# Output-projection stage: earlier start after attention, matmul order of the last weight pair, and placement of the group variance, modulation columns and activation-table load

A Trainium2 kernel in raw Bass, reviewed for correctness before it was run.

## The reference

~~~python
import math
import jax, jax.numpy as jnp
from jax import lax
import numpy as np
D_MODEL = 2048
BATCH = 1
SEQ = 256
DEPTH = 1
SB_HEADS = 8
SB_HEAD_DIM = 128
SB_WIDTH = SB_HEADS * SB_HEAD_DIM
MLA_HEADS = 8
MLA_NOPE_DIM = 128
MLA_ROPE_DIM = 64
MLA_V_DIM = 128
MLA_Q_RANK = 512
MLA_KV_RANK = 256
MLA_WIDTH = MLA_HEADS * MLA_V_DIM
MLA_QK_DIM = MLA_NOPE_DIM + MLA_ROPE_DIM
MIX_WIDTH = SB_WIDTH + MLA_WIDTH
ROPE_THETA = 10000.0
Q_BLOCK = 128
IN_PROJ_WIDTH = 3 * SB_WIDTH + MLA_Q_RANK + MLA_KV_RANK + MLA_ROPE_DIM
IN_SPLITS = [SB_WIDTH, 2 * SB_WIDTH, 3 * SB_WIDTH, 3 * SB_WIDTH + MLA_Q_RANK,
             3 * SB_WIDTH + MLA_Q_RANK + MLA_KV_RANK]
PEER_HEADS = 8
PEER_N_KEYS = 128
PEER_N_EXPERTS = PEER_N_KEYS * PEER_N_KEYS
PEER_QUERY_DIM = 256
PEER_HALF = PEER_QUERY_DIM // 2
PEER_TOPK = 16
PEER_CHUNK = 128
NORM_EPS = 1e-6
kernel_name = "hymba_sba_mla_peer_adaln_block"
def rmsnorm(x, g):
    xf = x.astype(jnp.float32)
    y = xf * lax.rsqrt(jnp.mean(xf * xf, axis=-1, keepdims=True) + NORM_EPS)
    return (y * g.astype(jnp.float32)).astype(x.dtype)
def rope_tables(positions, dtype):
    inv_freq = ROPE_THETA ** (-jnp.arange(0, MLA_ROPE_DIM, 2, dtype=jnp.float32) / MLA_ROPE_DIM)
    ang = positions.astype(jnp.float32)[..., None] * inv_freq
    return jnp.cos(ang).astype(dtype), jnp.sin(ang).astype(dtype)
def apply_rope(x, cos, sin):
    half = x.shape[-1] // 2
    x1, x2 = x[..., :half], x[..., half:]
    return jnp.concatenate([x1 * cos - x2 * sin, x2 * cos + x1 * sin], axis=-1)
def stick_breaking_attention(q, k, v):
    seq = q.shape[1]
    scale = SB_HEAD_DIM ** -0.5
    outs = []
    for blk in range(seq // Q_BLOCK):
        start = blk * Q_BLOCK
        end = start + Q_BLOCK
        z = jnp.einsum('bqhd,bkhd->bhqk', q[:, start:end], k[:, :end]).astype(jnp.float32) * scale
        t_idx = start + jnp.arange(Q_BLOCK)[:, None]
        s_idx = jnp.arange(end)[None, :]
        mask = s_idx < t_idx
        log_one_minus = jnp.where(mask, jax.nn.log_sigmoid(-z), 0.0)
        between = lax.cumsum(log_one_minus, axis=3, reverse=True) - log_one_minus
        weights = jnp.where(mask, jnp.exp(jax.nn.log_sigmoid(z) + between), 0.0)
        outs.append(jnp.einsum('bhqk,bkhd->bqhd', weights.astype(v.dtype), v[:, :end]))
    return jnp.concatenate(outs, axis=1)
def mla_attention(q_nope, q_pe, k_nope, k_pe, v):
    seq = q_nope.shape[1]
    scale = MLA_QK_DIM ** -0.5
    outs = []
    for blk in range(seq // Q_BLOCK):
        start = blk * Q_BLOCK
        end = start + Q_BLOCK
        s = (jnp.einsum('bqhd,bkhd->bhqk', q_nope[:, start:end], k_nope[:, :end])
             + jnp.einsum('bqhr,bkr->bhqk', q_pe[:, start:end], k_pe[:, :end]))
        s = s.astype(jnp.float32) * scale
        t_idx = start + jnp.arange(Q_BLOCK)[:, None]
        s_idx = jnp.arange(end)[None, :]
        s = jnp.where(s_idx <= t_idx, s, -jnp.inf)
        p = jax.nn.softmax(s, axis=-1)
        outs.append(jnp.einsum('bhqk,bkhd->bqhd', p.astype(v.dtype), v[:, :end]))
    return jnp.concatenate(outs, axis=1)
def peer_ffn(h, w_q, keys1, keys2, u_tab, v_tab):
    b, s, d = h.shape
    q = jnp.einsum('bsd,dq->bsq', h, w_q).reshape(b, s, PEER_HEADS, 2, PEER_HALF)
    s1 = jnp.einsum('bshq,hnq->bshn', q[..., 0, :], keys1)
    s2 = jnp.einsum('bshq,hnq->bshn', q[..., 1, :], keys2)
    v1, i1 = lax.top_k(s1, PEER_TOPK)
    v2, i2 = lax.top_k(s2, PEER_TOPK)
    cand = (v1[..., :, None] + v2[..., None, :]).reshape(b, s, PEER_HEADS, PEER_TOPK * PEER_TOPK)
    cand_idx = (i1[..., :, None] * PEER_N_KEYS + i2[..., None, :]).reshape(b, s, PEER_HEADS, PEER_TOPK * PEER_TOPK)
    best, pos = lax.top_k(cand, PEER_TOPK)
    expert_idx = jnp.take_along_axis(cand_idx, pos, axis=-1)
    gates = jax.nn.softmax(best.astype(jnp.float32), axis=-1).astype(h.dtype)
    n_blk = (b * s) // PEER_CHUNK
    hc = h.reshape(n_blk, PEER_CHUNK, d)
    ic = expert_idx.reshape(n_blk, PEER_CHUNK, PEER_HEADS, PEER_TOPK)
    gc = gates.reshape(n_blk, PEER_CHUNK, PEER_HEADS, PEER_TOPK)
    def block_fn(args):
        hx, ix, gx = args
        u = jnp.take(u_tab, ix, axis=0)
        act = jax.nn.gelu(jnp.einsum('chkd,cd->chk', u, hx), approximate=False)
        vv = jnp.take(v_tab, ix, axis=0)
        return jnp.einsum('chk,chkd->cd', gx * act, vv)
    y = lax.map(block_fn, (hc, ic, gc))
    return y.reshape(b, s, d)
def setup_inputs(seed: int = 0) -> dict:
    key = jax.random.key(seed)
    ks = jax.random.split(key, 24)
    f32 = jnp.float32
    D = D_MODEL
    def nrm(k, shape, scale):
        return jax.random.normal(k, shape, f32) * scale
    def gain(k, shape):
        return 1.0 + 0.02 * jax.random.normal(k, shape, f32)
    offset = jax.random.randint(ks[2], (BATCH, 1), 0, 1024, dtype=jnp.int32)
    positions = (offset + jnp.arange(SEQ, dtype=jnp.int32)[None, :]).astype(jnp.int32)
    return {
        "x": nrm(ks[0], (BATCH, SEQ, D), 1.0),
        "c": nrm(ks[1], (BATCH, D), 1.0),
        "positions": positions,
        "w_ada": nrm(ks[3], (DEPTH, D, 6 * D), D ** -0.5),
        "b_ada": nrm(ks[4], (DEPTH, 6 * D), 0.02),
        "norm1_g": gain(ks[5], (DEPTH, D)),
        "w_in": nrm(ks[6], (DEPTH, D, IN_PROJ_WIDTH), D ** -0.5),
        "mla_q_norm_g": gain(ks[7], (DEPTH, MLA_Q_RANK)),
        "w_uq": nrm(ks[8], (DEPTH, MLA_Q_RANK, MLA_HEADS * MLA_QK_DIM), MLA_Q_RANK ** -0.5),
        "mla_kv_norm_g": gain(ks[9], (DEPTH, MLA_KV_RANK)),
        "w_ukv": nrm(ks[10], (DEPTH, MLA_KV_RANK, MLA_HEADS * (MLA_NOPE_DIM + MLA_V_DIM)), MLA_KV_RANK ** -0.5),
        "out_norm_sba_g": gain(ks[11], (DEPTH, SB_WIDTH)),
        "out_norm_mla_g": gain(ks[12], (DEPTH, MLA_WIDTH)),
        "w_o": nrm(ks[13], (DEPTH, MIX_WIDTH, D), MIX_WIDTH ** -0.5),
        "norm2_g": gain(ks[14], (DEPTH, D)),
        "w_peer_q": nrm(ks[15], (DEPTH, D, PEER_HEADS * PEER_QUERY_DIM), D ** -0.5),
        "peer_keys1": nrm(ks[16], (DEPTH, PEER_HEADS, PEER_N_KEYS, PEER_HALF), PEER_HALF ** -0.5),
        "peer_keys2": nrm(ks[17], (DEPTH, PEER_HEADS, PEER_N_KEYS, PEER_HALF), PEER_HALF ** -0.5),
        "peer_u": nrm(ks[18], (DEPTH, PEER_N_EXPERTS, D), D ** -0.5),
        "peer_v": nrm(ks[19], (DEPTH, PEER_N_EXPERTS, D), PEER_HEADS ** -0.5),
        "final_norm_g": gain(ks[20], (D,)),
    }
def reference(x, c, positions, w_ada, b_ada, norm1_g, w_in, mla_q_norm_g, w_uq, mla_kv_norm_g, w_ukv,
              out_norm_sba_g, out_norm_mla_g, w_o, norm2_g, w_peer_q, peer_keys1, peer_keys2,
              peer_u, peer_v, final_norm_g):
    b, s, d = x.shape
    cos, sin = rope_tables(positions, x.dtype)
    c_act = jax.nn.silu(c)
    for l in range(DEPTH):
        mod = (c_act @ w_ada[l] + b_ada[l])[:, None, :]
        sh1, sc1, g1, sh2, sc2, g2 = jnp.split(mod, 6, axis=-1)
        h = rmsnorm(x, norm1_g[l]) * (1.0 + sc1) + sh1
        proj = h @ w_in[l]
        sq, sk, sv, cq, ckv, kr = jnp.split(proj, IN_SPLITS, axis=-1)
        sb_out = stick_breaking_attention(
            sq.reshape(b, s, SB_HEADS, SB_HEAD_DIM),
            sk.reshape(b, s, SB_HEADS, SB_HEAD_DIM),
            sv.reshape(b, s, SB_HEADS, SB_HEAD_DIM)).reshape(b, s, SB_WIDTH)
        q = (rmsnorm(cq, mla_q_norm_g[l]) @ w_uq[l]).reshape(b, s, MLA_HEADS, MLA_QK_DIM)
        q_nope = q[..., :MLA_NOPE_DIM]
        q_pe = apply_rope(q[..., MLA_NOPE_DIM:], cos[:, :, None, :], sin[:, :, None, :])
        kv = (rmsnorm(ckv, mla_kv_norm_g[l]) @ w_ukv[l]).reshape(b, s, MLA_HEADS, MLA_NOPE_DIM + MLA_V_DIM)
        k_nope = kv[..., :MLA_NOPE_DIM]
        v_mla = kv[..., MLA_NOPE_DIM:]
        k_pe = apply_rope(kr, cos, sin)
        mla_out = mla_attention(q_nope, q_pe, k_nope, k_pe, v_mla).reshape(b, s, MLA_WIDTH)
        mixed = jnp.concatenate([rmsnorm(sb_out, out_norm_sba_g[l]),
                                 rmsnorm(mla_out, out_norm_mla_g[l])], axis=-1) @ w_o[l]
        x = x + g1 * mixed
        h2 = rmsnorm(x, norm2_g[l]) * (1.0 + sc2) + sh2
        x = x + g2 * peer_ffn(h2, w_peer_q[l], peer_keys1[l], peer_keys2[l], peer_u[l], peer_v[l])
    return rmsnorm(x, final_norm_g)
_drawn_inputs = setup_inputs
def setup_inputs(seed=0):
    import zlib
    import numpy as np
    out = dict(_drawn_inputs(seed))
    spreads = {}
    factors = {'norm1_g': 3.943,
     'mla_q_norm_g': 8.0,
     'mla_kv_norm_g': 4.349,
     'out_norm_sba_g': 14.246,
     'out_norm_mla_g': 14.623,
     'norm2_g': 10.403,
     'final_norm_g': 8.47}
    for name, (base, spread) in spreads.items():
        noise = np.random.default_rng([zlib.crc32(name.encode()), seed]).standard_normal(out[name].shape)
        drawn = base * np.exp(spread * noise) if base else spread * noise
        out[name] = __import__('jax').numpy.asarray(drawn.astype(out[name].dtype))
    for name, factor in factors.items():
        out[name] = (out[name] * factor).astype(out[name].dtype)
    return out
~~~

## The kernel before

This version passed the check below.

Parts that the change does not touch are left out, as marked.

~~~python
import math
from contextlib import ExitStack
import numpy as np
import concourse.bass as bass
from concourse import mybir
ALU = mybir.AluOpType
ACT = mybir.ActivationFunctionType
AX = mybir.AxisListType
F32 = mybir.dt.float32
F32R = mybir.dt.float32r
I32 = mybir.dt.int32
U32 = mybir.dt.uint32
P = 128
D = 2048
KC = D // P
T = 256
TT = T // P
H = 8
QR, KVR, ROPE, HALF = 512, 256, 64, 32
NK = 128
TOPK = 16
SB_SCALE = 128 ** -0.5
MLA_SCALE = 192 ** -0.5
EPS = 1e-6
NEG = -1e30
NTILES = NK
SLOTS = TT * H * TOPK
KB = 1024
def build(nc, x, c, positions, w_ada, b_ada, norm1_g, w_in, mla_q_norm_g, w_uq, mla_kv_norm_g,
# ... lines 30 to 32 left out
    nc_sem = lambda name: ctx.enter_context(nc.semaphore(name))
    BASE = 16512
    A, B, C, E = BASE, BASE + 128 * KB, BASE + 172 * KB, BASE + 196 * KB
# ... lines 36 to 130 left out
    ps = nc.alloc_psum_tensor("ps", [P, 8, 512], F32)
    filled = [nc_sem(f"bank{b}_filled") for b in range(8)]
    emptied = [nc_sem(f"bank{b}_emptied") for b in range(8)]
    unit, used = {}, [0] * 8
    def plan(names, banks):
        for k, name in enumerate(names):
            b = banks[k % len(banks)]
# ... lines 138 to 150 left out
    def empty(ins, name):
        ins.then_inc(emptied[unit[name][0]], 1)
    def copied(eng, name):
        b, o = unit[name]
        eng.wait_ge(emptied[b], o + 1)
    class Steps:
# ... lines 157 to 162 left out
        def wait(self, eng, n=None):
            eng.wait_ge(self.sem, self.n if n is None else n)
    vec_steps, act_steps, pool_steps = Steps("vector_steps"), Steps("scalar_steps"), Steps("gpsimd_steps")
    ada_view = w_ada[0].rearrange("(kc p) n -> p kc n", p=P)
# ... lines 167 to 178 left out
    def load(eng, name, half, *pieces, whole=False):
        slot, n = item[name]
        if n:
            eng.wait_ge(*ring_read[slot][n - 1][1 if whole else half])
        for dst, src in pieces:
            eng.dma_start(dst, src).then_inc(ring_loaded[slot][half], 16)
# ... lines 185 to 190 left out
    KH = KC // 2
    EARLY = 2 * KC
    ada_late_loaded = [nc_sem(f"ada_late{b}_loaded") for b in range(3)]
    ada_last_loaded = [nc_sem(f"ada_last{b}_loaded") for b in range(3)]
    LAST_PIECES = 6 * KC - 3
# ... lines 196 to 236 left out
    IN_ITEMS = [("cq", 3 * n_in, 512), ("ckv", 3 * n_in + QR, KVR + ROPE),
                ("q0", 0, 512), ("q1", 512, 512), ("k0", n_in, 512), ("k1", n_in + 512, 512),
                ("v0", 2 * n_in, 512), ("v1", 2 * n_in + 512, 512)]
    OPENING = ("cq", "ckv", "q0")
# ... lines 241 to 252 left out
    PAIRS = KC // 2
    def halves_read(high_read, n, last):
        return (high_read, PAIRS * n + PAIRS // 2 + 1), unit_read(last)
    const_ready, vec_loaded, x_loaded, pos_loaded = map(nc_sem, ("const_ready", "vec_loaded", "x_loaded", "pos_loaded"))
# ... lines 257 to 286 left out
    VA = [(norm1_g, 0, 16), (norm2_g, 16, 16), (b_ada, 32, 96)]
    VB = [(c, 0, 16), (mla_q_norm_g, 16, 4), (mla_kv_norm_g, 20, 2), (out_norm_sba_g, 22, 8), (out_norm_mla_g, 30, 8), (final_norm_g.unsqueeze(0), 38, 16)]
# ... lines 289 to 299 left out
    class Pair:
        def __init__(self, name, c, m, high, width=512):
            self.c, self.name, self.m, self.width = c, name, m, width
            self.slot = item[name][0]
# ... lines 304 to 307 left out
        def chunks(self, columns):
            return columns.rearrange("p (k n) -> p k n", k=2)[:, :, 0:self.width]
        def of(self, part, k, lo=0, n=None):
            return part[:, k, lo:self.width if n is None else lo + n]
        def make_high(self, act, made, read):
            if self.m % (PAIRS // 2) == 0:
                loaded(act, self.name, self.m // (PAIRS // 2))
            if self.c >= self.depth:
                act.wait_ge(read, self.c - self.depth + 1)
            nc.scalar.copy(self.high, self.whole).then_inc(made, 1)
        def make_low(self, dve, high_made, done):
            dve.wait_ge(high_made, self.c + 1)
            nc.vector.tensor_tensor(self.low, self.whole, self.high.bitcast(F32), ALU.subtract).then_inc(done, 1)
    def contract(half, lhs, rhs, kc):
        for k in range(kc):
# ... lines 323 to 362 left out
    WIDTH = {name: width for name, _, width in IN_ITEMS}
    COL = {name: col for name, col, _ in IN_ITEMS}
    ADA_IN, ADA_OUT = 71, 86
    ada_after = {c: (37 + (c - 4) * 11 // 18, 37 + (c - 3) * 11 // 18) for c in range(4, 22)}
    ada_after.update({c: (48 + (c - 25) * 11 // 15, 48 + (c - 24) * 11 // 15) for c in range(25, 40)})
    JOBS = 2 * H
# ... lines 369 to 372 left out
    SCALED, DECAY, WEIGHT = 0, 1, 2
    PROB, PROBT = 0, 1
# ... lines 375 to 394 left out
    QJOBS = TT * H
    HALF_SLOTS = SLOTS // TT
    BY_VECTOR = tuple(SLOTS - TOPK + k for k in (1, 3, 5, 8, 10, 13))
# ... lines 398 to 404 left out
    LAST = SLOTS - len(u_rows)
# ... lines 406 to 417 left out
    def mark_used(ins, n):
        ins.then_inc(last_used if n >= LAST else v_used[n % len(v_rows)], 1)
    by_tensor = [n for n in range(SLOTS) if n not in BY_VECTOR]
    with nc.Block() as block:
# ... lines 422 to 555 left out
        def _(pe):
# ... lines 557 to 647 left out
            w = group(pe, "w_uq", H * 192, QR // P)
            copied(pe, "cqT0")
            copied(pe, "cqT1")
            for u in range(4):
                bank = take(pe, f"uq{u}")
# ... lines 653 to 663 left out
            w = group(pe, "w_ukv", 2 * n_in, KVR // P)
            copied(pe, "ckvT")
            for u in range(4):
                bank = take(pe, f"kn{u}")
# ... lines 668 to 687 left out
            def scores(j):
                if j < 2:
                    copied(pe, ("k1_1", "qpeT1")[j])
                h, bank = j // 2, take(pe, f"z{j}")
                if j % 2 == 0:
                    nc.tensor.matmul(bank[:, 0:T], sbk[:, h, 0:P], sbq[:, h, :], start=True, stop=True)
                    ins = nc.tensor.matmul(bank[:, T:T + P], sbk[:, h, P:T], sbq[:, h, P:T], start=True, stop=True)
                else:
                    for i in range(TT):
                        o = bank[:, P * i:P * i + P * (i + 1)]
# ... lines 698 to 701 left out
            def middle(j):
                k, bank = (j // 2) % 2, take(pe, f"r{j}")
                if j % 2 == 0:
# ... lines 705 to 708 left out
                    ins = nc.tensor.matmul(bank[:, T:T + P], tri[:, :], d[:, T:T + P], start=True, stop=True)
                else:
                    pe.wait_ge(probs_ready, j // 2 + 1)
                    for b in range(3):
                        ins = nc.tensor.transpose(bank[:, P * b:P * b + P], ma[k][:, PROB, P * b:P * b + P], ident[:, :])
                fill(ins, f"r{j}")
            def values(j):
                h, k = j // 2, (j // 2) % 2
                if j % 2 == 0:
                    pe.wait_ge(weights_ready, h + 1)
                    w, val = za[k][:, WEIGHT, :], sbv
                else:
                    copied(pe, f"r{j}")
                    w, val = ma[k][:, PROBT, :], vm
                bank = take(pe, f"o{j}")
# ... lines 724 to 726 left out
            def squares(j):
                pe.wait_ge(squares_ready, j + 1)
                for t in range(TT):
                    o = TT * (j % 2) + t
                    ins = nc.tensor.matmul(ps[:, 6, o:o + 1], sq[:, j % 2, P * t:P * t + P], ones[:, 0:1],
                                           start=(j == 0 and t == 0), stop=(j >= JOBS - 2), skip_group_check=True)
                ins.then_inc(squares_summed, 1)
            pe.wait_ge(emptied[6], before_retrieval[6])
            for k in range(JOBS + 6):
                for stage, j in steps(k, (0, scores), (6, squares), (4, values), (2, middle)):
                    stage(j)
            def gate_rows():
                for g in range(4):
                    bank = take(pe, f"gb{g}")
                    for q in range(4):
                        col = modc[:, G1 + 4 * g + q:G1 + 4 * g + q + 1]
                        ins = nc.tensor.matmul(bank[:, P * q:P * q + P], col.broadcast_to([P, P]), ident[:, :], start=True, stop=True)
                    fill(ins, f"gb{g}")
            def key_rows(u):
                if u == 0:
                    pe.wait_ge(keys_loaded, 32)
                bank = take(pe, f"kT{u}")
                for q in range(4):
                    ins = nc.tensor.transpose(bank[:, P * q:P * q + P], knat[:, u // 2, 4 * (u % 2) + q, :], ident[:, :])
                fill(ins, f"kT{u}")
            for n in range(4):
                for m in range(PAIRS):
                    w = Pair(f"w_o{n}", PAIRS * n + m, m, wo_high)
                    g = m // (PAIRS // 2)
                    if m % (PAIRS // 2) == 0:
                        banks = [take(pe, f"w{n}_{g}_{t}") for t in range(TT)]
                    if n == 0:
                        pe.wait_ge(mix_low, 2 * m + 2)
                    pe.wait_ge(w_low, w.c + 1)
                    for part, mine in ((w.high, (mix_high_part, mix_low_part)), (w.low, (mix_high_part,))):
                        for k in range(2):
                            h = 2 * m + k
                            for mixed in mine:
                                first = h % H == 0 and part is w.high and mixed is mix_high_part
                                last = h % H == H - 1 and part is w.low
                                for t in range(TT):
                                    ins = nc.tensor.matmul(banks[t], mixed[:, h, P * t:P * t + P], w.of(part, k),
                                                           start=first, stop=last)
                                    if last:
                                        fill(ins, f"w{n}_{g}_{t}")
                        if part is w.high:
                            ins.then_inc(w_high_read, 1)
                    if n == 0 and m == 1:
                        gate_rows()
                    if n == 2 and m == 5:
                        ada_cols(4)
                    if n == 3 and m >= 6:
                        key_rows(2 * m - 12)
                        key_rows(2 * m - 11)
            for u in range(8):
                pe.wait_ge(xs2_act, 1 + u // 4)
                pe.wait_ge(xs2_vec, 1 + u // 4)
                bank = take(pe, f"h2T{u}")
                for k in range(2):
                    for t in range(TT):
                        ins = nc.tensor.transpose(bank[:, T * k + P * t:T * k + P * t + P],
                                                  xs2[:, t, P * (2 * u + k):P * (2 * u + k) + P], ident[:, :])
                fill(ins, f"h2T{u}")
            for u in range(4):
                copied(pe, f"kT{u}")
            def score(u):
                copied(pe, f"p{u}")
                bank = take(pe, f"sc{u}")
                for s in range(2):
                    for t in range(TT):
                        ins = nc.tensor.matmul(bank[:, P * (2 * s + t):P * (2 * s + t) + P], pq[:, u % 2, s, P * t:P * t + P],
# ... lines 798 to 805 left out
            for u in range(H):
                name, bank = f"w_pq{u // 2}", take(pe, f"p{u}")
                for m in range(PAIRS):
                    if u == 0:
                        copied(pe, f"h2T{m}")
                    if u % 2 == 0 and m % (PAIRS // 2) == 0:
                        loaded(pe, name, m // (PAIRS // 2))
                    for k in range(2):
                        ch = 2 * m + k
                        for s in range(2):
                            lo = 512 * ch + P * (2 * (u % 2) + s)
                            ins = nc.tensor.matmul(bank[:, T * s:T * s + T], ring[item[name][0]][:, lo:lo + P], h2T[:, ch, :],
                                                   start=(ch == 0 and s == 0), stop=(ch == KC - 1), skip_group_check=True)
                    if u % 2 and m == PAIRS // 2 - 1:
                        ins.then_inc(q_half_read, 1)
                    if u > 1 and m == 0:
# ... lines 822 to 840 left out
            def row_products(n, buf, i):
                for c in range(4):
                    if n == 0:
                        copied(pe, f"g2b{c}")
                    if n == HALF_SLOTS:
                        pe.wait_ge(y_taken, c + 1)
                    last = n % HALF_SLOTS == HALF_SLOTS - 1
                    ins = nc.tensor.matmul(ps[:, c, :], diag[i % len(diag)][:, :], buf[:, 512 * c:512 * c + 512],
                                           start=(n % HALF_SLOTS == 0), stop=last)
                    if last and c < 3:
                        ins.then_inc(summed, 1)
                mark_used(ins, n)
# ... lines 853 to 867 left out
            ROUND = len(v_rows)
# ... lines 869 to 880 left out
        def _(act):
            copied(act, "vecB")
            nc.scalar.activation(cact[:, :], vcB[:, 0:KC], ACT.Exp, scale=-1.0).then_inc(silu_exp, 1)
            act.wait_ge(x_loaded, 16)
            scrap = ps[:, 2:6, :].rearrange("p b n -> p (b n)")
            for t in range(TT):
                ins = nc.scalar.activation(scrap, xs[:, t, :], ACT.Square, accum_out=st[:, t:t + 1])
# ... lines 888 to 903 left out
            def heads_out(name, i):
                dst, h = (sbq if name[0] == "q" else sbk), 4 * int(name[1]) + 2 * i
                empty(nc.scalar.copy(dst[:, h:h + 2, :].rearrange("p h t -> p (h t)"), full(act, f"{name}_{i}")), f"{name}_{i}")
            def values_out(name, t):
                g = int(name[1])
                empty(nc.scalar.copy(sbv[:, t, 512 * g:512 * g + 512], full(act, f"{name}_{t}")), f"{name}_{t}")
            def evict(name, i):
# ... lines 911 to 914 left out
                elif name[0] == "v":
                    values_out(name, i)
                else:
                    heads_out(name, i)
            def latent_squares():
                for t in range(TT):
                    copied(act, f"cq_{t}")
                    copied(act, f"ckv_{t}")
                for t in range(TT):
                    for g, (lo, n) in enumerate(((0, QR), (QR, KVR))):
# ... lines 925 to 951 left out
            for n, (name, _, _) in enumerate(IN_ITEMS[3:-1]):
                for i in range(2):
                    evicted[PAIRS * (n + 1) + 4 + i] = [(name, i)]
            for n, (name, _, width) in enumerate(IN_ITEMS[3:]):
                for m in range(PAIRS):
                    c = PAIRS * n + m
                    Pair(name, c, m, win_high, width).make_high(act, in_high, in_high_read)
                    for done in evicted.get(c, ()):
                        evict(*done)
                    if c == 7:
                        latent_squares()
                    if c == 16:
                        latent_std()
                    if c == 32:
                        latent_normed()
            for i in range(2):
                evict(IN_ITEMS[-1][0], i)
            for name, dst, gcol in [("cqT0", cqT[:, 0:2, :], 16), ("cqT1", cqT[:, 2:4, :], 18), ("ckvT", ckvT[:, :, :], 20)]:
                bank = full(act, name)
                for k in range(2):
                    ins = nc.scalar.activation(dst[:, k, :], bank[:, T * k:T * k + T], ACT.Copy,
                                               scale=vcB[:, gcol + k:gcol + k + 1])
                empty(ins, name)
            empty(nc.scalar.copy(kpeT[:, :, :].rearrange("p h t -> p (h t)"), full(act, "kpeT")), "kpeT")
            for u in range(4):
                empty(nc.scalar.copy(qnT[:, 2 * u:2 * u + 2, :].rearrange("p h t -> p (h t)"), full(act, f"uq{u}")), f"uq{u}")
            for u in range(4):
                empty(nc.scalar.copy(knT[:, 2 * u:2 * u + 2, :].rearrange("p h t -> p (h t)"), full(act, f"kn{u}")), f"kn{u}")
            for u in range(4):
                t, g = u // 2, u % 2
                empty(nc.scalar.copy(vm[:, t, 512 * g:512 * g + 512], full(act, f"vm{u}")), f"vm{u}")
            for u in range(2):
                empty(nc.scalar.copy(qpeT[:, 2 * u:2 * u + 2, :].rearrange("p h t -> p (h t)"), full(act, f"qpeT{u}")), f"qpeT{u}")
            def scaled_scores(j):
                if j % 2 == 0:
                    b = full(act, f"z{j}")
                    empty(nc.scalar.activation(za[(j // 2) % 2][:, SCALED, :], b[:, 0:384], ACT.Copy, scale=SB_SCALE), f"z{j}")
            def first(j):
                h, k = j // 2, (j // 2) % 2
                if j % 2 == 0:
                    w = za[k][:, WEIGHT, :]
                    act.wait_ge(neg_abs, h + 1)
                    act_steps.add(nc.scalar.activation(w, w, ACT.Exp))
                    act_steps.wait(act)
                    nc.scalar.activation(w, w, ACT.Ln, bias=1.0).then_inc(log_term, 1)
                else:
                    act.wait_ge(row_max, h + 1)
                    for i in range(TT):
                        s = ma[k][:, PROB, P * i:P * i + P * (i + 1)]
                        ins = nc.scalar.activation(s, s, ACT.Exp, bias=mxd[:, k, 2 + i:3 + i], scale=MLA_SCALE,
                                                   accum_out=mxd[:, k, 4 + i:5 + i])
                    ins.then_inc(row_exp, 1)
            def second(j):
                h, k = j // 2, (j // 2) % 2
                if j % 2 == 0:
                    w = za[k][:, WEIGHT, :]
                    act.wait_ge(log_weight, h + 1)
                    nc.scalar.activation(w, w, ACT.Exp).then_inc(weight_exp, 1)
                else:
                    b = full(act, f"r{j}")
                    empty(nc.scalar.copy(ma[k][:, PROBT, :], b[:, 0:384]), f"r{j}")
            def head_out(j):
                m = mix[:, j // 2 + H * (j % 2), :]
                b = full(act, f"o{j}")
                if j >= 2:
                    act.wait_ge(squares_summed, j - 1)
                nc.scalar.activation(sq[:, j % 2, :], b[:, 0:T], ACT.Square).then_inc(squares_ready, 1)
                g = 22 + j // 2 + H * (j % 2)
                empty(nc.scalar.activation(m, b[:, 0:T], ACT.Copy, scale=vcB[:, g:g + 1]), f"o{j}")
            nc.scalar.preload_act_table_set("natural_log_exp_and_others")
            for k in range(JOBS + 6):
                for stage, j in steps(k, (5, head_out), (3, second), (0, scaled_scores), (1, first)):
                    stage(j)
            def gate_rows_out():
                for g in range(4):
                    b = full(act, f"gb{g}")
                    empty(nc.scalar.copy(g1b[:, 512 * g:512 * g + 512], b), f"gb{g}")
            def group_std():
                act.wait_ge(grp_var, 1)
                nc.scalar.activation(rs_g[:, :], rs_g[:, :], ACT.Sqrt).then_inc(grp_std, 1)
            def first_group(n, t):
                b = full(act, f"w{n}_0_{t}")
                if n:
                    act.wait_ge(x2_part, 2 * n - 1 + t)
                empty(nc.scalar.activation(tmpo[:, t, :], b, ACT.Copy, scale=rs_g[:, t:t + 1]), f"w{n}_0_{t}")
            def square(m):
                n, t = m // 2, m % 2
                act.wait_ge(x2_part, m + 1)
                if m:
                    act.wait_ge(x2_squared, m)
                nc.scalar.activation(junk2[:, :], x2[:, t, 512 * n:512 * n + 512], ACT.Square,
                                     accum_out=st[:, 8 + 4 * t + n:9 + 4 * t + n]).then_inc(x2_squared, 1)
            act.wait_ge(squares_summed, JOBS)
            for n in range(4):
                for m in range(PAIRS):
                    if n == 0:
                        nc.scalar.copy(mix_high_part[:, 2 * m:2 * m + 2, :], mix[:, 2 * m:2 * m + 2, :]).then_inc(mix_high, 2)
                    Pair(f"w_o{n}", PAIRS * n + m, m, wo_high).make_high(act, w_high, w_high_read)
                    if n == 0 and m == 4:
                        group_std()
                        gate_rows_out()
                    if n and m in (0, 1):
                        if n == 1 and m == 0:
                            act.wait_ge(grp_rstd, 1)
                        first_group(n - 1, m)
                    if n and m in (6, 7):
                        square(2 * n - 2 + m - 6)
                    if n == 3 and m in (5, 6):
                        first_group(3, m - 5)
            for u in range(4):
                b = full(act, f"kT{u}")
                empty(nc.scalar.copy(kT[:, 4 * u:4 * u + 4, :].rearrange("p h n -> p (h n)"), b), f"kT{u}")
            square(6)
            square(7)
            act.wait_ge(x2_var, 1)
            nc.scalar.activation(st[:, 2:4], st[:, 2:4], ACT.Sqrt).then_inc(x2_std, 1)
            act.wait_ge(x2_rstd, 1)
            for c in range(2):
# ... lines 1070 to 1120 left out
            for q in range(QJOBS):
# ... lines 1122 to 1134 left out
                for k in range(TOPK):
                    n = TOPK * q + k
                    if n not in BY_VECTOR:
# ... lines 1138 to 1140 left out
                        nc.scalar.activation(diag[i % len(diag)][:, :], ident[:, :], ACT.Copy,
                                             scale=hidden[:, q % 4, k:k + 1]).then_inc(diagonal, 1)
            nc.scalar.preload_act_table_set("sqrt_and_others")
            for c in range(4):
                square(1, c)
            std(1)
        @block.vector
        def _(dve):
# ... lines 1149 to 1152 left out
            full(dve, "vecA")
            empty(nc.vector.tensor_copy(vcA[:, :], ps[:, unit["vecA"][0], 0:P]), "vecA")
            full(dve, "vecB")
            empty(nc.vector.tensor_copy(vcB[:, :], ps[:, unit["vecB"][0], 0:54]), "vecB")
            dve.wait_ge(silu_exp, 1)
            step(nc.vector.tensor_scalar_add(cact[:, :], cact[:, :], 1.0))
# ... lines 1159 to 1163 left out
            dve.wait_ge(row_var, 1)
            nc.vector.tensor_scalar(st[:, 2:4], st[:, 0:2], 1.0 / D, EPS, ALU.mult, ALU.add).then_inc(row_var, 1)
            dve.wait_ge(row_std, 1)
            nc.vector.reciprocal(st[:, 2:4], st[:, 2:4]).then_inc(row_rstd, 1)
# ... lines 1168 to 1176 left out
            MAGIC = 1.5 * 2 ** 23
# ... lines 1178 to 1206 left out
            def latent_var():
                dve.wait_ge(lat_ms, 1)
                lm = st[:, 4:8].rearrange("p (t g) -> p g t", g=2)
                step(nc.vector.tensor_scalar(lm[:, 0, :], lm[:, 0, :], 1.0 / QR, EPS, ALU.mult, ALU.add))
                nc.vector.tensor_scalar(lm[:, 1, :], lm[:, 1, :], 1.0 / KVR, EPS, ALU.mult, ALU.add).then_inc(lat_var, 1)
            def latent_rstd():
                dve.wait_ge(lat_std, 1)
# ... lines 1214 to 1229 left out
            def move_h(m):
                if m == 0:
                    for u in range(8):
                        copied(dve, f"xT{u}")
                for ch in (2 * m, 2 * m + 1):
                    ins = nc.vector.tensor_scalar(hT[:, ch, :], hT[:, ch, :], a1c[:, ch:ch + 1],
# ... lines 1236 to 1243 left out
            for j in range(4):
# ... lines 1245 to 1249 left out
                if j < 3:
                    for kc in range(KC):
                        first_step(j + 1, kc)
                else:
                    opened_read_through(dve, 3, 0)
                    ada_sums(32, 34)
            for n, (name, _, width) in enumerate(IN_ITEMS[3:]):
                for m in range(PAIRS):
                    c = PAIRS * n + m
                    Pair(name, c, m, win_high, width).make_low(dve, in_high, in_low)
                    if c == 1:
# ... lines 1261 to 1278 left out
            for t in range(TT):
# ... lines 1280 to 1289 left out
                empty(ins, f"qpe{t}")
                copied(dve, f"qpe{t}")
                nc.vector.tensor_tensor(q[:, :, HALF:ROPE], r1, r2, ALU.add).then_inc(qpe_ready, 1)
                dve.wait_ge(qpe_ready, t + 1)
# ... lines 1294 to 1299 left out
            def begin(j):
                h, k = j // 2, (j // 2) % 2
                if j % 2 == 0:
                    copied(dve, f"z{j}")
                    if h >= 2:
                        full(dve, f"o{j - 4}")
                    z = za[k][:, SCALED, :]
                    nc.vector.scalar_tensor_tensor(out=za[k][:, WEIGHT, :], in0=z, scalar=-1.0, in1=z,
                                                   op0=ALU.mult, op1=ALU.min).then_inc(neg_abs, 1)
                else:
                    b = full(dve, f"z{j}")
                    if h >= 2:
                        full(dve, f"r{j - 4}")
                    s = ma[k][:, PROB, :]
                    empty(nc.vector.tensor_tensor(s, b[:, 0:384], mask_mla[:, :], ALU.add), f"z{j}")
                    copied(dve, f"z{j}")
                    for i in range(TT):
                        v.add(nc.vector.reduce_max(mxd[:, k, i:i + 1], s[:, P * i:P * i + P * (i + 1)], AX.X))
# ... lines 1318 to 1328 left out
            def second(j):
                h, k = j // 2, (j // 2) % 2
                if j % 2 == 0:
                    w = za[k][:, WEIGHT, :]
                    b = full(dve, f"r{j}")
                    empty(nc.vector.scalar_tensor_tensor(out=w, in0=b[:, 0:384], scalar=-1.0, in1=za[k][:, SCALED, :],
                                                         op0=ALU.mult, op1=ALU.add), f"r{j}")
                    copied(dve, f"r{j}")
                    nc.vector.tensor_scalar(w, w, 0.0, None, ALU.min).then_inc(log_weight, 1)
                else:
                    dve.wait_ge(row_exp, h + 1)
                    step(nc.vector.reciprocal(mxd[:, k, 6:8], mxd[:, k, 4:6]))
                    for i in range(TT):
                        s = ma[k][:, PROB, P * i:P * i + P * (i + 1)]
                        ins = nc.vector.tensor_scalar(s, s, mxd[:, k, 6 + i:7 + i], None, ALU.mult)
                    ins.then_inc(probs_ready, 1)
            def masked(j):
                h, k = j // 2, (j // 2) % 2
                if j % 2 == 0:
                    w = za[k][:, WEIGHT, :]
                    dve.wait_ge(weight_exp, h + 1)
                    nc.vector.tensor_tensor(diagonals(w), diagonals(w), mask_sb[:, :].unsqueeze(1).broadcast_to([P, 2, P]),
                                            ALU.mult).then_inc(weights_ready, 1)
            for k in range(JOBS + 6):
                for stage, j in steps(k, (1, begin), (2, second), (3, masked), (1, decay)):
                    stage(j)
            v = vec_steps
            def step(ins):
                v.add(ins)
                v.wait(dve)
            dve.wait_ge(squares_summed, JOBS)
            nc.vector.tensor_scalar(rs_g[:, :], ps[:, 6, 0:2 * TT], 1.0 / (H * P), EPS, ALU.mult, ALU.add).then_inc(grp_var, 1)
            def mixed_low(m):
                dve.wait_ge(mix_high, 2 * m + 2)
                h = slice(2 * m, 2 * m + 2)
                nc.vector.tensor_tensor(mix_low_part[:, h, :], mix[:, h, :], mix_high_part[:, h, :].bitcast(F32),
                                        ALU.subtract).then_inc(mix_low, 2)
            def first_added(t):
                cols, tmp = slice(1536, 2048), tmpo[:, t, :]
                copied(dve, f"w3_0_{t}")
                step(nc.vector.tensor_tensor(tmp, tmp, g1b[:, cols], ALU.mult))
                step(nc.vector.tensor_tensor(x2[:, t, cols], x2[:, t, cols], tmp, ALU.add))
            def second_added(t):
                cols, tmp = slice(1536, 2048), tmpo[:, t, :]
                b = full(dve, f"w3_1_{t}")
                empty(nc.vector.scalar_tensor_tensor(out=tmp, in0=b, scalar=rs_g[:, TT + t:TT + t + 1], in1=g1b[:, cols],
                                                     op0=ALU.mult, op1=ALU.mult), f"w3_1_{t}")
                copied(dve, f"w3_1_{t}")
                nc.vector.tensor_tensor(x2[:, t, cols], x2[:, t, cols], tmp, ALU.add).then_inc(x2_part, 1)
            def residual(n, t):
                m, cols = 2 * n + t, slice(512 * n, 512 * n + 512)
                b = full(dve, f"w{n}_1_{t}")
                copied(dve, f"w{n}_0_{t}")
                tmp = tmpo[:, t, :]
                empty(nc.vector.scalar_tensor_tensor(out=tmp, in0=b, scalar=rs_g[:, TT + t:TT + t + 1], in1=tmp,
                                                     op0=ALU.mult, op1=ALU.add), f"w{n}_1_{t}")
                copied(dve, f"w{n}_1_{t}")
                if m == 0:
                    dve.wait_ge(x2_loaded, 16)
                    copied(dve, "gb3")
                nc.vector.tensor_tensor(tmp, tmp, g1b[:, cols], ALU.mult).then_inc(x2_mixed, 1)
                dve.wait_ge(x2_mixed, m + 1)
                nc.vector.tensor_tensor(x2[:, t, cols], x2[:, t, cols], tmp, ALU.add).then_inc(x2_part, 1)
            def a2_columns():
                ada_finish(4)
                dve.wait_ge(ada_bias, 7)
                nc.vector.scalar_tensor_tensor(out=a2c[:, :], in0=modc[:, SC2:SC2 + KC], scalar=1.0,
                                               in1=vcA[:, KC:2 * KC], op0=ALU.add, op1=ALU.mult).then_inc(a2_ready, 1)
            ada = iter(range(ADA_IN, ADA_OUT))
            for n in range(4):
                for m in range(PAIRS):
                    if n == 0:
                        mixed_low(m)
                    Pair(f"w_o{n}", PAIRS * n + m, m, wo_high).make_low(dve, w_high, w_low)
                    if n == 0 and m == 5:
                        dve.wait_ge(grp_std, 1)
                        nc.vector.reciprocal(rs_g[:, :], rs_g[:, :]).then_inc(grp_rstd, 1)
                        dve.wait_ge(grp_rstd, 1)
                    if n and m in (4, 5):
                        residual(n - 1, m - 4)
                    if (n, m) in ((1, 0), (1, 1), (1, 2), (1, 3), (1, 6), (1, 7), (2, 0), (2, 1), (2, 2), (2, 6), (2, 7), (3, 0), (3, 1), (3, 2), (3, 3)):
                        ada_sum(next(ada))
                    if n == 3 and m == 6:
                        a2_columns()
                    if n == 3 and m == 7:
                        first_added(0)
                        first_added(1)
            second_added(0)
            second_added(1)
            dve.wait_ge(x2_squared, 8)
            step(nc.vector.reduce_sum(st[:, 0:2], st[:, 8:16].rearrange("p (t n) -> p t n", n=4), AX.X))
            nc.vector.tensor_scalar(st[:, 2:4], st[:, 0:2], 1.0 / D, EPS, ALU.mult, ALU.add).then_inc(x2_var, 1)
            dve.wait_ge(x2_std, 1)
            nc.vector.reciprocal(st[:, 2:4], st[:, 2:4]).then_inc(x2_rstd, 1)
            dve.wait_ge(x2_rstd, 1)
            for c in range(2):
# ... lines 1425 to 1431 left out
            def top16(part, values, places, src, again):
                first, second = ((values[:, k:k + 8], places[:, k:k + 8]) for k in (0, 8))
                if part == 0:
                    nc.vector.max(first[0], src)
                elif part == 1:
                    nc.vector.max_index(first[1], first[0], src)
                    nc.vector.match_replace(again, first[0], src, -3e38)
                elif part == 2:
                    nc.vector.max(second[0], again)
                else:
                    nc.vector.max_index(second[1], second[0], again)
                fence()
# ... lines 1444 to 1470 left out
            RETRIEVAL = 17
            def retrieve(part, q):
                t, h = divmod(q, H)
                if part == 0 and t == 0:
                    copied(dve, f"sc{h}")
                if part < 8:
                    side = part // 4
# ... lines 1478 to 1480 left out
                elif part < 13:
                    top16(part - 9, tk_v[:, 2, :], tk_i[:, 2, :], cand[:, 0, :], cand[:, 1, :])
                else:
                    (places, match, pick, select)[part - 13](*((q,) if part in (13, 16) else ()))
            def dot(n):
                buf, landed, count = next_slot(n, u_rows, u_landed)
                q, k = divmod(n, TOPK)
                dve.wait_ge(landed, count)
                if n == 0:
                    copied(dve, "h2_3")
                if n == HALF_SLOTS:
                    copied(dve, "h2_7")
                nc.vector.scalar_tensor_tensor(out=buf[:, :], in0=buf[:, :], scalar=1.0, in1=h2[:, q // H, :], op0=ALU.mult,
                                               op1=ALU.mult, accum_out=hidden[:, q % 4, k:k + 1]).then_inc(dots, 1)
# ... lines 1495 to 1501 left out
            def take_sums(t, c):
                cols = slice(512 * c, 512 * c + 512)
                if c < 3:
                    dve.wait_ge(summed, 3 * t + c + 1)
                else:
                    used_up(dve, HALF_SLOTS * (t + 1) - 1)
                nc.vector.tensor_tensor(scaled[t][:, cols], ps[:, c, :], g2b[:, cols], ALU.mult).then_inc(y_taken, 1)
            def residual(t, c):
                cols = slice(512 * c, 512 * c + 512)
                dve.wait_ge(y_taken, 4 * t + c + 1)
                nc.vector.tensor_tensor(x2[:, t, cols], x2[:, t, cols], scaled[t][:, cols], ALU.add).then_inc(y_added, 1)
            def variance(t):
                dve.wait_ge(y_squared, 4 * t + 4)
                step(nc.vector.reduce_sum(st[:, t:t + 1], st[:, 8 + 4 * t:12 + 4 * t], AX.X))
                nc.vector.tensor_scalar(st[:, 2 + t:3 + t], st[:, t:t + 1], 1.0 / D, EPS, ALU.mult, ALU.add).then_inc(y_var, 1)
            def normed(t):
                dve.wait_ge(y_std, t + 1)
# ... lines 1519 to 1576 left out
_INS = ["x", "c", "positions", "w_ada", "b_ada", "norm1_g", "w_in", "mla_q_norm_g", "w_uq", "mla_kv_norm_g", "w_ukv",
        "out_norm_sba_g", "out_norm_mla_g", "w_o", "norm2_g", "w_peer_q", "peer_keys1", "peer_keys2", "peer_u",
        "peer_v", "final_norm_g"]
def kernel(**inputs):
# ... lines 1581 to 1584 left out
    for name in _INS:
        a = np.ascontiguousarray(inputs[name])
        arrays[f"in_{name}"] = a
        args.append(nc.dram_tensor(f"in_{name}", a.shape, mybir.dt.from_np(a.dtype), kind="ExternalInput").ap())
    args.append(nc.dram_tensor("out_0", (1, T, D), F32, kind="ExternalOutput").ap())
# ... lines 1590 to 1593 left out
~~~

## The change

The change shortens the hand-over from attention to the `w_o` projection. Scalar and Vector begin splitting `mix` into high and low parts as soon as the head outputs are stored, and the group-variance read moves into the projection loop. On the last weight pair the Tensor engine finishes all products of the first token tile before the second, so that tile's bank is released sooner. The modulation columns of group 4 move two pairs earlier, and the Exp/Ln table load moves ahead of evictions that only need Copy.

~~~diff
--- before.py
+++ after.py
@@ -757,24 +757,31 @@
                         banks = [take(pe, f"w{n}_{g}_{t}") for t in range(TT)]
                     if n == 0:
                         pe.wait_ge(mix_low, 2 * m + 2)
                     pe.wait_ge(w_low, w.c + 1)
-                    for part, mine in ((w.high, (mix_high_part, mix_low_part)), (w.low, (mix_high_part,))):
-                        for k in range(2):
-                            h = 2 * m + k
-                            for mixed in mine:
-                                first = h % H == 0 and part is w.high and mixed is mix_high_part
-                                last = h % H == H - 1 and part is w.low
-                                for t in range(TT):
-                                    ins = nc.tensor.matmul(banks[t], mixed[:, h, P * t:P * t + P], w.of(part, k),
-                                                           start=first, stop=last)
-                                    if last:
-                                        fill(ins, f"w{n}_{g}_{t}")
-                        if part is w.high:
-                            ins.then_inc(w_high_read, 1)
+                    products = [(part, k, mixed) for part, mine in ((w.high, (mix_high_part, mix_low_part)), (w.low, (mix_high_part,)))
+                                for k in range(2) for mixed in mine]
+                    def product(part, k, mixed, t):
+                        h = 2 * m + k
+                        ins = nc.tensor.matmul(banks[t], mixed[:, h, P * t:P * t + P], w.of(part, k),
+                                               start=h % H == 0 and part is w.high and mixed is mix_high_part,
+                                               stop=h % H == H - 1 and part is w.low)
+                        if h % H == H - 1 and part is w.low:
+                            fill(ins, f"w{n}_{g}_{t}")
+                        return ins
+                    if w.c == 4 * PAIRS - 1:
+                        for t in range(TT):
+                            for p in products:
+                                product(*p, t)
+                    else:
+                        for p in products:
+                            for t in range(TT):
+                                ins = product(*p, t)
+                            if p is products[3]:
+                                ins.then_inc(w_high_read, 1)
                     if n == 0 and m == 1:
                         gate_rows()
-                    if n == 2 and m == 5:
+                    if n == 2 and m == 3:
                         ada_cols(4)
                     if n == 3 and m >= 6:
                         key_rows(2 * m - 12)
                         key_rows(2 * m - 11)
@@ -974,8 +981,9 @@
                 empty(ins, name)
             empty(nc.scalar.copy(kpeT[:, :, :].rearrange("p h t -> p (h t)"), full(act, "kpeT")), "kpeT")
             for u in range(4):
                 empty(nc.scalar.copy(qnT[:, 2 * u:2 * u + 2, :].rearrange("p h t -> p (h t)"), full(act, f"uq{u}")), f"uq{u}")
+            nc.scalar.preload_act_table_set("natural_log_exp_and_others")
             for u in range(4):
                 empty(nc.scalar.copy(knT[:, 2 * u:2 * u + 2, :].rearrange("p h t -> p (h t)"), full(act, f"kn{u}")), f"kn{u}")
             for u in range(4):
                 t, g = u // 2, u % 2
@@ -1017,9 +1025,8 @@
                     act.wait_ge(squares_summed, j - 1)
                 nc.scalar.activation(sq[:, j % 2, :], b[:, 0:T], ACT.Square).then_inc(squares_ready, 1)
                 g = 22 + j // 2 + H * (j % 2)
                 empty(nc.scalar.activation(m, b[:, 0:T], ACT.Copy, scale=vcB[:, g:g + 1]), f"o{j}")
-            nc.scalar.preload_act_table_set("natural_log_exp_and_others")
             for k in range(JOBS + 6):
                 for stage, j in steps(k, (5, head_out), (3, second), (0, scaled_scores), (1, first)):
                     stage(j)
             def gate_rows_out():
@@ -1040,12 +1047,14 @@
                 if m:
                     act.wait_ge(x2_squared, m)
                 nc.scalar.activation(junk2[:, :], x2[:, t, 512 * n:512 * n + 512], ACT.Square,
                                      accum_out=st[:, 8 + 4 * t + n:9 + 4 * t + n]).then_inc(x2_squared, 1)
-            act.wait_ge(squares_summed, JOBS)
             for n in range(4):
                 for m in range(PAIRS):
                     if n == 0:
+                        copied(act, f"o{4 * m + 2 if 2 * m < H else 4 * m + 3 - 2 * H}")
+                        if m == PAIRS - 1:
+                            act.wait_ge(squares_summed, JOBS)
                         nc.scalar.copy(mix_high_part[:, 2 * m:2 * m + 2, :], mix[:, 2 * m:2 * m + 2, :]).then_inc(mix_high, 2)
                     Pair(f"w_o{n}", PAIRS * n + m, m, wo_high).make_high(act, w_high, w_high_read)
                     if n == 0 and m == 4:
                         group_std()
@@ -1355,10 +1364,8 @@
             v = vec_steps
             def step(ins):
                 v.add(ins)
                 v.wait(dve)
-            dve.wait_ge(squares_summed, JOBS)
-            nc.vector.tensor_scalar(rs_g[:, :], ps[:, 6, 0:2 * TT], 1.0 / (H * P), EPS, ALU.mult, ALU.add).then_inc(grp_var, 1)
             def mixed_low(m):
                 dve.wait_ge(mix_high, 2 * m + 2)
                 h = slice(2 * m, 2 * m + 2)
                 nc.vector.tensor_tensor(mix_low_part[:, h, :], mix[:, h, :], mix_high_part[:, h, :].bitcast(F32),
@@ -1399,8 +1406,11 @@
                 for m in range(PAIRS):
                     if n == 0:
                         mixed_low(m)
                     Pair(f"w_o{n}", PAIRS * n + m, m, wo_high).make_low(dve, w_high, w_low)
+                    if n == 0 and m == 1:
+                        dve.wait_ge(squares_summed, JOBS)
+                        nc.vector.tensor_scalar(rs_g[:, :], ps[:, 6, 0:2 * TT], 1.0 / (H * P), EPS, ALU.mult, ALU.add).then_inc(grp_var, 1)
                     if n == 0 and m == 5:
                         dve.wait_ge(grp_std, 1)
                         nc.vector.reciprocal(rs_g[:, :], rs_g[:, :]).then_inc(grp_rstd, 1)
                         dve.wait_ge(grp_rstd, 1)
~~~

## The check

The check is the build for the chip, then a run in the instruction-level simulator with its race detector on. The run must end, and the outputs must be finite and agree with the reference within bounds. The ways it can end:

A. it passes
B. a data race: two accesses to the same memory (SBUF, PSUM or DRAM) that nothing orders, a PSUM bank conflict among them
C. a semaphore race: a wait that different increments can meet, or an increment or clear that is not ordered with a wait and can change what the wait sees
D. deadlock or hang: instructions wait on each other for ever, whether the build finds the cycle, the simulator stops, or the run times out
E. NaN or inf turns up in an output or on the way
F. wrong values: finite, but they differ from the reference by more than the check allows
G. a read of memory that was never written or still holds another tile's data, or an access out of bounds
H. the build refuses the kernel: no space, an operand or instruction that the hardware rules do not allow, or a check of the builder such as low-precision accumulation
I. the chip stops the program with an error

## The review, before the run

**Early writes after attention.** Scalar no longer waits for `squares_summed` before its first `mix_high_part` copy. This matters if the new buffers share memory with attention buffers.
- When Scalar leaves the attention loop it has passed `full(act, "o15")` in `head_out(15)`, so `values(15)` is complete on Tensor.
- By the stage offsets, `values(15)` runs at k=19, `squares(14)` at 20 and `squares(15)` at 21. Only the reads of `sq` and `ones` are still outstanding.
- Vector's attention work feeds `values` through `weights_ready` and `probs_ready`, so it is ordered as well.
- Of the attention buffers only `sq` is exposed. It is 2 KB per partition, the size of `mix_high_part[:, 14:16, :]`. Scalar waits for `squares_summed` exactly at `m == PAIRS - 1`, which fits an overlay there.
- The `grp_var` wait in `group_std` at m=4 already carries that order. What stays unseen is whether `wo_high`, `mix_low_part` or earlier heads touch `sq`.

**Same-engine read of `mix`.** Pair m needs heads 2m and 2m+1.
- For m<4 the later job is 4m+2. For m≥4 it is 2(2m−7)+1 = 4m−13, and `4 * m + 3 - 2 * H` gives the same.
- m=3 gives o14 and m=7 gives o15. The earlier head precedes it on the same engine. Scalar itself did these increments, so the wait cannot block for ever.

**Bank 6 (least trusted).** Vector's read of `ps[:, 6, 0:2 * TT]` used to precede `mixed_low(0)`, so every projection matmul came after it through `mix_low`.
- It now follows `make_low` of pair 1. Tensor's pairs 0 and 1, and `gate_rows()` after pair 1, can run before it.
- The read has no `emptied` increment. If `w0_0_*` or `gb*` were planned on bank 6, this would be a PSUM race.
- `pe.wait_ge(emptied[6], before_retrieval[6])` stands at the start of attention. If the snapshot covers everything up to retrieval, no projection unit can be on bank 6, because that wait could never be met. The name supports this, but the plan is not visible.
- `w0_1_*` would be safe in any case: pair 4 needs `w_low` 5, which comes after the read.

**Product reordering.** `products` has four high entries, then two low ones. `products[3]` is the last high product, and its last `ins` is t=1, as before.
- Start and stop conditions are unchanged. Each bank sees its terms in the same order, so the numerics match.
- `fill` still happens once per t.
- The closure is called at once, so late binding does no harm.

**`w_high_read` count.** The last pair no longer increments, so the total is 31. `make_high(31)` needs 32−depth. `halves_read` asks at most 8·3+5 = 29. The second half waits on the unit passed as `last`. It must be the t=1 unit, since the old order also issued the t=1 matmul last. A hidden wait for 32 would hang, but none is visible.

**Earlier release of `w3_1_0`.** `second_added(0)` touches `tmpo`, `x2` and that bank while t=1 products continue in the other bank. `square(6)` comes after all four `kT` evictions, and `kT2` and `kT3` follow the final products.

**`ada_cols(4)` at (2,3).** Sums start at 71 and the ninth slot, (2,2), is sum 79, the last of group 4 (64..79). Vector does it before `make_low` of pair (2,3), which Tensor has already waited for. Sum 80 comes at (2,6). A bank whose previous occupant is `w1_1_*` would still be emptied at Vector's (2,4) and (2,5), with `w_high_read` at 20, so no cycle appears.

**Variance chain.** Vector (0,1) → `grp_var` → Scalar (0,4) → `grp_std` → Vector (0,5) runs forward. `squares_summed` 16 needs only attention work.

**Table load.** Only copies lie between the new place and the attention loop. The Trainium skill's page "ScalarE: Activation LUTs" says copy is in every table set.

Chances: A 68, B 17, C 2, D 6, E 1, F 3, G 1, H 2, I 0.

Forecast: A

## The result

The version passed the check. It also gave the right result on a Trainium2 chip.

## An earlier try

An earlier version of this change failed with a data race:

~~~text
RaceCondition: Single-core race (core 0)
READ(mix_92) without proper synchronization with prior op WRITE(mix_92) which is Activation instruction #203, but this READ is only synchronized with Activation instructions through #201.
Prior Instruction I-5867 : ACT Activation out=[dt.float32@mix_92_set+1792:[[4096, 128], [1, 256]]] in=[dt.float32@ps_set+2048:[[4096, 128], [1, 256]], 0, dt.float32@vcB_156_set+29:[[54, 128], [1, 1]], 0] func=ActivationFunctionType.Copy  update:S[bank4_emptied]++1
Current Instruction I-5880 : ACT TensorCopy out=[dt.float32r@mix_high_part_121_set+1536:[[4096, 128], [1, 512]]] in=[dt.float32@mix_92_set+1536:[[4096, 128], [1, 512]]]  update:S[mix_high]+=2
~~~

From that version to this one:

~~~diff
--- before.py
+++ after.py
@@ -1042,22 +1042,22 @@
                     act.wait_ge(x2_part, 2 * n - 1 + t)
                 empty(nc.scalar.activation(tmpo[:, t, :], b, ACT.Copy, scale=rs_g[:, t:t + 1]), f"w{n}_0_{t}")
             def square(m):
                 n, t = m // 2, m % 2
                 act.wait_ge(x2_part, m + 1)
                 if m:
                     act.wait_ge(x2_squared, m)
                 nc.scalar.activation(junk2[:, :], x2[:, t, 512 * n:512 * n + 512], ACT.Square,
                                      accum_out=st[:, 8 + 4 * t + n:9 + 4 * t + n]).then_inc(x2_squared, 1)
-            full(act, f"o{JOBS - 1}")
             for n in range(4):
                 for m in range(PAIRS):
                     if n == 0:
+                        copied(act, f"o{4 * m + 2 if 2 * m < H else 4 * m + 3 - 2 * H}")
                         if m == PAIRS - 1:
                             act.wait_ge(squares_summed, JOBS)
                         nc.scalar.copy(mix_high_part[:, 2 * m:2 * m + 2, :], mix[:, 2 * m:2 * m + 2, :]).then_inc(mix_high, 2)
                     Pair(f"w_o{n}", PAIRS * n + m, m, wo_high).make_high(act, w_high, w_high_read)
                     if n == 0 and m == 4:
                         group_std()
                         gate_rows_out()
                     if n and m in (0, 1):
                         if n == 1 and m == 0:
~~~

## Which parts matter

Each of these was run through the same check:

- the change without its part at lines 761 to 776 (from `for part, mine in ((w.high, (mix_high_part, mix_low_part)), (w.low, (m`) of the kernel before: passed the check
- the change without its part at lines 1044 to 1044 (from `act.wait_ge(squares_summed, JOBS)`) of the kernel before: passed the check
- the change without its part at lines 1359 to 1403 (from `dve.wait_ge(squares_summed, JOBS)`) of the kernel before: passed the check

## Why

**Splitting `mix` on Scalar.** The earlier try decides this place. It opened the projection with `full(act, f"o{JOBS - 1}")` and had no wait per pair, and the detector refused it.
- The read starts at `mix_92_set+1536`. With 256 columns per head that is head 6, and 512 elements cover heads 6 and 7, so it is pair m=3.
- The write is at +1792, head 7, with scale column 29 = 22 + 7. That is job 14's Copy in `head_out`, reading bank 4 and incrementing `bank4_emptied`.
- The report says the read was ordered only through Activation instruction #201, while the write is #203. By the stage offsets, Scalar's tail is the `PROBT` copy of r15, then job 14's Square and Copy, then job 15's. Counting back from #203, job 14's Copy, that makes #201 the r15 copy, which fits `copied(pe, f"r{j}")` in `values(15)`. A filled o15 bank therefore proves r15's copy finished, and nothing later on Scalar.

The final version adds `copied(act, f"o{4 * m + 2 if 2 * m < H else 4 * m + 3 - 2 * H}")`. At m=3 this is o14, the flagged write. At m=4 it is o3 (heads 8 and 9 are jobs 1 and 3), and at m=7 it is o15. Scalar's own Copies make these increments, so the wait cannot hang. An index one job too low at m=3 would leave the write of head 7 uncovered again (not run).

The version before did not need this wait. `squares_summed` at 16 implies job 15's Square, which follows job 14's Copy on Scalar. Moving that wait to m=7 removed this incidental cover for m=3.

**Restoring the early wait.** The run without the part at line 1044 passed. It only puts an order back, so it does not show that the new waits are dispensable.

**The group variance.** Vector now reads `ps[:, 6, 0:2 * TT]` after `make_low` of pair 1, under `dve.wait_ge(squares_summed, JOBS)`. The change passed both with this move and without it (lines 1359 to 1403). If the snapshot covers it, a projection or gate unit planned on bank 6 would have left `pe.wait_ge(emptied[6], before_retrieval[6])` at the start of attention unmet, as the review said; the run ended. The chain runs forward: `grp_var` at Vector (0,1), `group_std` at Scalar m=4, `grp_rstd` at Vector m=5.

**Order of the last pair.** Each bank still receives its products in the same sequence, with the same `start` and `stop`, and one `fill` per t. Only the interleaving of the two banks changes. The last pair drops its `w_high_read` increment, so the total is 31; the visible demand in `halves_read` is 8·3+5 = 29. A wait for 32 would have hung, and the run ended. The run without lines 761 to 776 passed too; those lines hold both this reordering and the `ada_cols(4)` move.

**`ada_cols(4)` at (2,3).** The list gives (2,2) the ninth number from 71, which is 79, so ten sums or more are not needed if group 4 ends at 79. The definition of the group is left out, and the passing run supports it.

**Table load.** Only Copy evictions lie between the new place and the attention loop. No run separated this part.

**Not settled.** No run removes the new `copied` wait for single pairs. For m=5, 6 and 7, `group_std` already waits on a chain through Scalar's later `w_high` increments, so `copied` looks redundant there (not run). Whether `sq` shares memory with a projection buffer, which would explain the `squares_summed` wait at m=7, lies in code left out.

## On a chip

This version also gave the right result on a Trainium2 chip, so little is left open for these inputs. One right result does not measure the margin of each ordering. The Trainium skill's page "VectorE: DVE Perf Modes" reports stale same-engine reads without a semaphore on Vector, and for a ScalarE accumulator output used as the next operation's scale; nothing shown measures the plain Scalar write-then-copy that the detector flagged.

## The review in hindsight

The forecast was right, and the step that carried it was the index table for the new wait: "m=3 gives o14 and m=7 gives o15." The earlier try failed exactly at m=3, on job 14's Copy.

The review named bank 6 as least trusted, because the bank plan is not printed; the change passes with the variance read in either place. Its sentence "Of the attention buffers only `sq` is exposed." concerns new buffers that share memory with attention buffers. The read of `mix` is a different exposure, which it took up under the new wait: job 14's Copy is on Scalar, after everything that a filled o15 bank proves complete, and only `copied(act, ...)` orders it before the read at m=3. The review checked that this wait names the right job and cannot block, but did not say that it is indispensable there, nor that the old `squares_summed` wait had covered that write before. Following that wait back to job 15's Square, which comes after job 14's Copy, would have shown it.

The counts for `w_high_read`, `ada_cols(4)` and the variance chain agree with the passing run.

## What to carry to other kernels

When a wait is moved later, list every access it covered by accident, including writes and reads on one and the same engine: here a wait meant for a sum of squares had also ordered a Copy before its reader. Program order on one engine did not satisfy the race detector, and a signal from another engine covers, of the waiting engine's own earlier work, only what the signalling engine had waited for, directly or through others, before it gave the signal. Replace the lost cover with a wait on the producing instruction's own increment, and check its index at each reader.
